# A change to a kernel

A Trainium2 kernel in raw Bass. Each change is traced through the code before it is run; then its result is given, and at the end why.

## The inputs

From the reference program:

~~~python
D_MODEL = 1024
BATCH = 1
SEQ = 512
DEPTH = 2
DEC_BATCH = 8
DEC_SEQ = 8
PAST_LEN = 4096
PAGE_SIZE = 128
N_A_LAYERS = DEPTH // 2
N_B_LAYERS = DEPTH - N_A_LAYERS
D_RNN = D_MODEL
RG_BLOCKS = 8
RG_BLOCK_W = D_RNN // RG_BLOCKS
CONV_W = 4
RG_C = 8.0
HEAD_DIM = 64
N_HEADS = D_MODEL // HEAD_DIM
N_KV_HEADS = 4
GROUP = N_HEADS // N_KV_HEADS
WINDOW = 128
ROPE_THETA = 10000.0
N_KEYS = 128
N_EXPERTS = N_KEYS * N_KEYS
PEER_HEADS = 8
PEER_TOPK = 16
D_KEY = 256
PEER_CHUNK = 128
EPS = 1e-6
kernel_name = 'yoco_rglru_swa_sink_peer_step'
_drawn_inputs = setup_inputs
def setup_inputs(seed: int = 0) -> dict:
    key = jax.random.key(seed)
    ks = jax.random.split(key, 32)
    f32 = jnp.float32
    def nrm(k, shape, scale):
        return jax.random.normal(k, shape, f32) * scale
    def gain(k, shape):
        return 1.0 + 0.02 * jax.random.normal(k, shape, f32)
    na, nb = N_A_LAYERS, N_B_LAYERS
    a0 = jax.random.uniform(ks[10], (na, D_RNN), f32, 0.9, 0.999)
    return {
        'x_prompt': nrm(ks[0], (BATCH, SEQ, D_MODEL), 1.0),
        'x_sample': nrm(ks[1], (DEC_BATCH, DEC_SEQ, D_MODEL), 1.0),
        'state_conv': nrm(ks[2], (na, DEC_BATCH, CONV_W - 1, D_RNN), 1.0),
        'state_h': nrm(ks[3], (na, DEC_BATCH, D_RNN), 0.5),
        'cache_k': nrm(ks[4], (DEC_BATCH, WINDOW, N_KV_HEADS, HEAD_DIM), 1.0),
        'cache_v': nrm(ks[5], (DEC_BATCH, WINDOW, N_KV_HEADS, HEAD_DIM), 1.0),
        'rg_norm': gain(ks[6], (na, D_MODEL)),
        'rg_w_in': nrm(ks[7], (na, D_MODEL, 2 * D_RNN), D_MODEL ** -0.5),
        'rg_conv_w': nrm(ks[8], (na, CONV_W, D_RNN), CONV_W ** -0.5),
        'rg_conv_b': nrm(ks[9], (na, D_RNN), 0.02),
        'rg_wa': nrm(ks[11], (na, RG_BLOCKS, RG_BLOCK_W, RG_BLOCK_W), RG_BLOCK_W ** -0.5),
        'rg_ba': nrm(ks[12], (na, D_RNN), 0.02),
        'rg_wx': nrm(ks[13], (na, RG_BLOCKS, RG_BLOCK_W, RG_BLOCK_W), RG_BLOCK_W ** -0.5),
        'rg_bx': nrm(ks[14], (na, D_RNN), 0.02),
        'rg_lambda': jnp.log(a0) - jnp.log1p(-a0),
        'rg_w_out': nrm(ks[15], (na, D_RNN, D_MODEL), D_RNN ** -0.5),
        'kv_norm': gain(ks[16], (D_MODEL,)),
        'w_kv': nrm(ks[17], (D_MODEL, 2 * N_KV_HEADS * HEAD_DIM), D_MODEL ** -0.5),
        'attn_norm': gain(ks[18], (nb, D_MODEL)),
        'w_q': nrm(ks[19], (nb, D_MODEL, N_HEADS * HEAD_DIM), D_MODEL ** -0.5),
        'sinks': nrm(ks[20], (nb, N_HEADS), 1.0),
        'w_o': nrm(ks[21], (nb, N_HEADS * HEAD_DIM, D_MODEL), (N_HEADS * HEAD_DIM) ** -0.5),
        'ffn_norm': gain(ks[22], (DEPTH, D_MODEL)),
        'peer_wq': nrm(ks[23], (DEPTH, D_MODEL, PEER_HEADS * D_KEY), D_MODEL ** -0.5),
        'peer_subkeys': nrm(ks[24], (DEPTH, 2, N_KEYS, D_KEY // 2), (D_KEY // 2) ** -0.5),
        'peer_u': nrm(ks[25], (DEPTH, N_EXPERTS, D_MODEL), D_MODEL ** -0.5),
        'peer_v': nrm(ks[26], (DEPTH, N_EXPERTS, D_MODEL), 0.1),
        'final_norm': gain(ks[27], (D_MODEL,)),
    }
def setup_inputs(seed=0):
    import zlib
    import numpy as np
    out = dict(_drawn_inputs(seed))
    spreads = {}
    factors = {'rg_ba': 8.0,
     'rg_bx': 7.859,
     'kv_norm': 2.856,
     'attn_norm': 8.0,
     'sinks': 12.006,
     'ffn_norm': 5.47,
     'final_norm': 9.624}
    for name, (base, spread) in spreads.items():
        noise = np.random.default_rng([zlib.crc32(name.encode()), seed]).standard_normal(out[name].shape)
        drawn = base * np.exp(spread * noise) if base else spread * noise
        out[name] = __import__('jax').numpy.asarray(drawn.astype(out[name].dtype))
    for name, factor in factors.items():
        out[name] = (out[name] * factor).astype(out[name].dtype)
    return out
~~~

## The kernel

This version passes the check below. Parts that the changes do not touch are left out, as marked.

~~~python
from contextlib import ExitStack
import concourse.bass as bass
from concourse import mybir
F32 = mybir.dt.float32
F32R = mybir.dt.float32r
U32 = mybir.dt.uint32
ALU = mybir.AluOpType
ACT = mybir.ActivationFunctionType
X = mybir.AxisListType.X
P = 128
D = 1024
NC = D // P
# ... lines 13 to 22 left out
KEYS = 128
# ... lines 24 to 36 left out
PAIRS = sum(n * w for _, n, w in PAIR_ROWS)
# ... lines 38 to 51 left out
P_SKS = P_SINK + NH
P_SK = P_SKS + 1
P_N = P_SK + 4 * KEYS
# ... lines 55 to 124 left out
        self.eng, self.sem, self.n = eng, sem, 0
# ... lines 126 to 142 left out
def decoder(nc, xin, consts, params, wts, wv, stconv, kcT, kc, vc, uT, u, v,
            yT, convP, hOut, kNew, vNewP, vNewS, kKeep, vKeep, convS, gate_dram, s_dram):
    with ExitStack() as ctx:
        sems = {}
        def sem(name):
            if name not in sems:
                sems[name] = ctx.enter_context(nc.semaphore(name))
            return sems[name]
        ps = ctx.enter_context(nc.psum_tensor("ps", [P, 8, 512], F32))
# ... lines 152 to 154 left out
        prm = base.take("prm", [P, P_N])
        rinv = base.take("rinv", [P, T])
        ones = base.take("ones", [P, P])
# ... lines 158 to 276 left out
        ACC, SCS, TURN, IOTA = 6, 6, 6, 7
        OUT, OUTS_B = 6, 7
# ... lines 279 to 284 left out
        def _(spq):
            for h in range(2):
                spq.dma_start(xT[:, 4 * h:4 * h + 4], xin[:, 4 * h:4 * h + 4]).then_inc(sem(f"x_loaded{h}"), 16)
            spq.dma_start(prm[:, :], params).then_inc(sem("params_loaded"), 16)
# ... lines 289 to 359 left out
            spq.wait_ge(sem("row_used"), after("row_used", 0, GATH))
# ... lines 361 to 383 left out
        def _(pool):
            pool.memset(eps[:, 0:1], EPS)
            pool.memset(ones[:, :], 1.0 / D).then_inc(sem("ones_ready"), 1)
# ... lines 387 to 448 left out
                    pool.wait_ge(sem("row_used"), after("row_used", l, k - ROWS + 1))
# ... lines 450 to 471 left out
        def _(act):
            def square(s):
# ... lines 474 to 477 left out
                    act.wait_ge(sem("row_used"), after("row_used", l, GATH))
# ... lines 479 to 495 left out
                if not s:
                    act.wait_ge(sem("ones_ready"), 1)
                    act.activation(eps[:, 1:2], eps[:, 0:1], ACT.Sqrt)
                    act.wait_ge(sem("params_loaded"), 16)
# ... lines 500 to 510 left out
            def rg_lru():
                square(0)
                act.activation(sp[:, 0], prm[:, P_LAM:P_LAM + NC], ACT.Exp, scale=-1.0
# ... lines 514 to 539 left out
                for k, (d0, dst, bias) in enumerate(((D_A, rg, P_BA), (D_X, ig, P_BX))):
                    take_gate(k)
                    for f in range(NC):
                        act.wait_ge(sem("tile_done"), d0 + f + 1)
                        act.activation(two(dst[:, f]), halves(dbank(d0 + f)), ACT.Sigmoid,
                                       bias=prm[:, bias + f:bias + f + 1]).then_inc(sem("d_free"), 1)
# ... lines 546 to 600 left out
            def hidden(l):
# ... lines 602 to 605 left out
                def copy_slots(t):
                    act.wait_ge(sem("turned"), after("turned", l, t + 1))
                    act.activation(slotT[:, :, t * P:(t + 1) * P],
                                   ps[:, TURN, 0:3 * P].rearrange("p (a t) -> p a t", a=3),
# ... lines 610 to 652 left out
                        act.wait_ge(sem("row_used"), after("row_used", l, S0))
# ... lines 654 to 674 left out
                        act.wait_ge(sem("row_used"), after("row_used", l, S0 + S1))
# ... lines 676 to 742 left out
        def _(dve):
# ... lines 744 to 757 left out
            def norm_apply(off, k, lag=2):
                for c in range(NC + lag):
                    if c < NC:
                        dve.scalar_tensor_tensor(xn[:, c], xT[:, c], prm[:, off + c:off + c + 1],
# ... lines 762 to 772 left out
            def rg_lru():
                dve.wait_ge(sem("params_loaded"), 16)
# ... lines 775 to 792 left out
                for f in range(NC):
# ... lines 794 to 798 left out
                    for k in range(CW):
                        w = prm[:, P_CW + k * NC + f:P_CW + k * NC + f + 1]
                        for o, i in zip(outs, tap(k)):
                            if k == 0:
                                ins = dve.tensor_scalar(o, i, w, prm[:, P_CB + f:P_CB + f + 1],
# ... lines 804 to 822 left out
                chain.did(dve.tensor_tensor(ah0[:, :, :], starts,
                                            prm[:, P_H0:P_H0 + NC * NB].rearrange("p (c b) -> p c b", c=NC),
# ... lines 825 to 902 left out
            def experts(l):
                rows_done = 0
                def dots(n):
                    nonlocal rows_done
                    for k in range(rows_done, min(rows_done + n, GATH)):
# ... lines 908 to 913 left out
                        if k == S0 + S1 + S0:
                            dve.wait_ge(sem("phid_ready"), after("phid_ready", l, 2))
                            chain.did(dve.tensor_tensor(phid[:, S0:], phid[:, S0:], pgate[:, S0:], ALU.mult))
                            dve.wait_ge(sem("row_used"), after("row_used", l, k))
                            chain.did(dve.tensor_copy(accS0[:, :], wide(ACC)))
# ... lines 919 to 924 left out
                                                     accum_out=phid[:, c:c + 1]).then_inc(sem("row_used"), 1)
                        elif c in (0, S0):
                            dve.tensor_scalar(wide(ACC), row, phid[:, c:c + 1], None, ALU.mult
                                              ).then_inc(sem("row_used"), 1)
                        else:
                            dve.wait_ge(sem("row_used"), after("row_used", l, k))
                            dve.scalar_tensor_tensor(wide(ACC), row, phid[:, c:c + 1], wide(ACC), ALU.mult, ALU.add
                                                     ).then_inc(sem("row_used"), 1)
# ... lines 933 to 1124 left out
                dve.wait_ge(sem("row_used"), after("row_used", l, GATH))
                dve.tensor_copy(accS1[:, :], wide(ACC)).then_inc(sem("a_copied"), 1)
                dve.wait_ge(sem("fold_done"), l + 1)
                dve.tensor_tensor(xT[:, :, TP:T], xT[:, :, TP:T], ps[:, ACC, :].rearrange("p (c t) -> p c t", c=NC),
# ... lines 1129 to 1148 left out
            def attention():
# ... lines 1150 to 1164 left out
                def scale_max(k, u):
# ... lines 1166 to 1181 left out
                    sk = prm[:, P_SINK + kv * GRP:P_SINK + (kv + 1) * GRP]
# ... lines 1183 to 1206 left out
                    ins.then_inc(sem("o_copied"), 1)
                def sample_scale(k, h):
                    dve.wait_ge(sem("p_scores"), k + 1)
                    chain.did(dve.scalar_tensor_tensor(
                        pss[:, 4 * h:4 * h + 4],
                        sbank(k).rearrange("p b (j k) -> p (b j) k", j=2)[:, :, 0:WIN + TS], HD ** -0.5,
                        atc[:, C_MS - C_COS:C_MS - C_COS + WIN + TS].unsqueeze(1).broadcast_to([P, NB // 2, WIN + TS]),
                        ALU.mult, ALU.add))
                    chain.settle()
                    dve.memset(mark[:, :], 0.0).then_inc(sem("pmax"), 1)
                def sample_max():
                    chain.did(dve.tensor_reduce(smS[:, 0], pss[:, :, :], X, ALU.max))
                    chain.settle()
                    chain.did(dve.tensor_scalar(smS[:, 0], smS[:, 0], prm[:, P_SKS:P_SKS + 1], None, ALU.max))
                    chain.settle()
                    chain.did(dve.tensor_scalar(smS[:, 3], smS[:, 0], -1.0, prm[:, P_SKS:P_SKS + 1], ALU.mult, ALU.add))
                    chain.settle()
                    dve.tensor_tensor(pss[:, :, :], pss[:, :, :],
                                      smS[:, 0].unsqueeze(2).broadcast_to([P, NB, WIN + TS]), ALU.subtract
                                      ).then_inc(sem("smax"), 1)
                def sample_normalise():
                    dve.wait_ge(sem("sexp"), 2)
                    chain.did(dve.tensor_reduce(smS[:, 4], pss[:, :, :], X, ALU.add))
                    chain.settle()
                    chain.did(dve.tensor_tensor(smS[:, 4], smS[:, 4], smS[:, 3], ALU.add))
                    chain.settle()
                    chain.did(dve.reciprocal(smS[:, 5], smS[:, 4]))
                    chain.settle()
                    dve.tensor_tensor(pss[:, :, :], pss[:, :, :],
                                      smS[:, 5].unsqueeze(2).broadcast_to([P, NB, WIN + TS]), ALU.mult
                                      ).then_inc(sem("s_ready"), 1)
                def sample_keep(bb):
                    dve.wait_ge(sem("s_out"), bb + 1)
                    for g in range(GRP):
                        e = g % 2
                        ins = dve.tensor_copy(
                            ob[e * HD:(e + 1) * HD, :, TP:T].rearrange("p (k c) (b s) -> p c b k s", k=NKV, b=NB)
                            [:, g // 2, 4 * bb:4 * bb + 4],
                            ps[0:HD, OUTS_B, :].rearrange("p (b k g s) -> p g b k s", b=4, k=NKV, g=GRP)[:, g])
                        if g < GRP - 1:
                            chain.did(ins)
                    ins.then_inc(sem("s_kept"), 1)
                def item(k):
                    if S_ITEM <= k < S_ITEM + 2:
                        sample_scale(k, k - S_ITEM)
                    else:
                        scale_max(k, k if k < S_ITEM else k - 2)
                for k in items_due(-1):
                    item(k)
                for u in range(UNITS):
                    normalise(u)
                    for k in items_due(u):
                        item(k)
                    if u:
                        keep(u - 1)
                    if u == EXP_AT - 1:
                        sample_max()
                    if u == SUM_AT_UNIT:
                        sample_normalise()
                    if u == KEEP_AT:
                        sample_keep(0)
                keep(UNITS - 1)
                sample_keep(1)
                dve.wait_ge(sem("s_kept"), 2)
                dve.wait_ge(sem("o_copied"), UNITS)
                chain.settle()
                dve.memset(mark[:, :], 0.0).then_inc(sem("x_whole"), NC)
                for c in range(NC):
                    low_half(X_O, c)
                add_residual(D_O, 3)
                dve.wait_ge(sem("d_free"), D_PQ1)
                dve.memset(mark[:, :], 0.0).then_inc(sem("x_ready"), 1)
            rg_lru()
            for l, (s, off) in enumerate(((1, N_F0), (3, N_F1))):
                if l == 1:
                    attention()
                norm_stats(s)
                norm_apply(off, (X_F0, X_F1)[l])
                experts(l)
            norm_stats(4)
# ... lines 1287 to 1295 stand in the diff
                    chunks = (0, NC - 2, NC - 1)
                for c in chunks:
                    if c or not s:
                        pe.wait_ge(sem("sq_ready"), SQ[s] + c + 1)
                    for h in range(2):
                        ins = pe.matmul(ps[:, 4 + h, 0:H2], ones[:, :], xn[:, c, h * H2:(h + 1) * H2],
                                        start=(c == 0), stop=(c == NC - 1))
                ins.then_inc(sem("sum_done"), 1)
            def project_tile(w, d, xk=None):
                pe.wait_ge(sem("w_split"), splits_made(w))
                if d >= 2:
                    pe.wait_ge(sem("d_free"), d - 1)
                a, b = high[:, w % 2], low[:, 2 + w % 2]
                for c in range(NC):
                    if xk is not None:
                        pe.wait_ge(sem("xl_ready"), xk * NC + c + 1)
                    for j, (m, x) in enumerate(((a, xh), (a, xl), (b, xh))):
                        for h in range(2):
                            ins = pe.matmul(ps[:, dbank(d) + h, 0:H2], m[:, c], x[:, c, h * H2:(h + 1) * H2],
                                            start=(c == 0 and j == 0), stop=(c == NC - 1 and j == 2))
                ins.then_inc(sem("tile_done"), 1)
            def project(w0, d0, n, k):
                for f in range(n):
                    project_tile(w0 + f, d0 + f, None if f else k)
            def rg_gates(w, d0):
                pe.wait_ge(sem(f"w_loaded{w % 2}"), 16 * loads_made(w))
                for f in range(NC):
                    d = d0 + f
                    pe.wait_ge(sem("xc_ready"), f + 1)
                    pe.wait_ge(sem("d_free"), d - 1)
                    for h in range(2):
                        ins = pe.matmul(ps[:, dbank(d) + h, 0:H2], raw[:, w % 2, f],
# ... lines 1328 to 1340 stand in the diff
                    for f in range(OUTS):
                        for j, (w, x) in enumerate(((outH, xh), (outH, xl), (outL, xh))):
                            for h in range(2):
                                ins = pe.matmul(ps[:, dbank(D_OUT + f) + h, 0:H2], w[:, f, c],
                                                x[:, c, h * H2:(h + 1) * H2],
                                                start=(c == 0 and j == 0), stop=(c == NC - 1 and j == 2))
                        if c == NC - 1:
                            ins.then_inc(sem("tile_done"), 1)
                for f in range(OUTS, NC):
                    project_tile(W_OUT + f, D_OUT + f)
            def experts(l):
                w0, d0 = (W_PQ0, W_PQ1)[l], (D_PQ0, D_PQ1)[l]
                def scores(j):
                    pe.wait_ge(sem("d_free"), d0 + j + 1)
                    if j >= 2:
                        pe.wait_ge(sem("sc_copied"), after("sc_copied", l, j - 1))
                    sk = prm[:, P_SK + (2 * l + j % 2) * KEYS:P_SK + (2 * l + j % 2 + 1) * KEYS]
                    for i, t in enumerate((*EARLY, LATE)):
                        ins = pe.matmul(ps[:, 4 + j % 2, i * KEYS:(i + 1) * KEYS], qT[:, j % 6, t * P:(t + 1) * P], sk,
                                        start=True, stop=True)
                    ins.then_inc(sem("sc_done"), 1)
                def sample_scores(q):
                    if q:
                        pe.wait_ge(sem("scS_read"), after("scS_read", l, q))
                    for j in range(4 * q, 4 * q + 4):
                        e, a = j // 2 % 2, j % 2
                        sk = prm[:, P_SK + (2 * l + a) * KEYS:P_SK + (2 * l + a + 1) * KEYS]
                        ins = pe.matmul(ps[e * SMP:(e + 1) * SMP, SCS, a * KEYS:(a + 1) * KEYS],
                                        qT[:, j % 6, TP:T], sk, start=True, stop=True)
                    ins.then_inc(sem("ss_done"), 1)
                def up(m):
                    pe.wait_ge(sem("lo_ready"), after("lo_ready", l, m + 1))
                    if m >= 2:
                        pe.wait_ge(sem("g_up"), after("g_up", l, m - 1))
                    a, b = high[:, (m + 2) % 3], low[:, m % 4]
                    for c in range(NC):
                        for k, (w, x) in enumerate(((a, xh), (a, xl), (b, xh))):
                            ins = pe.matmul(ps[:, m % 2, 0:DN], w[:, c], x[:, c, 0:DN],
                                            start=(c == 0 and k == 0), stop=(c == NC - 1 and k == 2))
                    ins.then_inc(sem("mm_done"), 1)
                def sparse_x():
                    for e in range(2):
                        for c in range(NC):
                            pe.matmul(ps[e * SMP:(e + 1) * SMP, XS0 + c // 4, (c % 4) * P:(c % 4 + 1) * P],
                                      xn[:, c, TP:T], ident, start=True, stop=True)
                    pe.wait_ge(sem("sc_copied"), after("sc_copied", l, 2 * PH))
                    for c in range(NC):
                        ins = pe.matmul(ps[:, XS1 + c // 4, (c % 4) * P:(c % 4 + 1) * P],
                                        xn[:, c, DN:TP], ident, start=True, stop=True)
                    ins.then_inc(sem("xs_done"), 1)
                def turn(t):
                    pe.wait_ge(sem("slots"), after("slots", l, t + 1))
                    if t:
                        pe.wait_ge(sem("slot_ready"), after("slot_ready", l, t))
                    for a in range(3):
                        ins = pe.transpose(ps[:, TURN, a * P:(a + 1) * P], slot[:, t % 2, a], ident)
                    ins.then_inc(sem("turned"), 1)
                def gates(g):
                    pe.wait_ge(sem("hot"), after("hot", l, g + 1))
                    if g >= 2:
                        pe.wait_ge(sem("g_copied"), after("g_copied", l, g - 1))
                    else:
                        pe.wait_ge(sem("row_used"), after("row_used", l, S0))
                    for i in range(4):
                        k = (4 * g + i) % HOTS
                        ins = pe.matmul(ps[:, 2 + g % 2, i * P:(i + 1) * P], hotB[:, k], hotA[:, k],
                                        start=True, stop=True)
                    ins.then_inc(sem("g_done"), 1)
                def down(n):
                    m = KEYS + n
                    pe.wait_ge(sem("vlo_ready"), after("vlo_ready", l, n + 1))
                    pe.wait_ge(sem("h_split"), after("h_split", l, n + 1))
                    vh = high[:, (m + 2) % 3].rearrange("p c d -> p (c d)")
                    vl = tile_low(m).rearrange("p c d -> p (c d)")
                    for c in (0, 2, 1):
                        if n == 0:
                            if c == 0:
                                pe.wait_ge(sem("g_copied"), after("g_copied", l, DN // 4))
                            elif c == 2:
                                pe.wait_ge(sem("g_up"), after("g_up", l, KEYS))
                            else:
                                pe.wait_ge(sem("row_used"), after("row_used", l, S0 + S1))
                        for i, (h, w) in enumerate(((hh, vh), (hh, vl), (hl, vh))):
                            for d in range(2):
                                ins = pe.matmul(ps[:, YC[c] + d, :], h[:, n % 3, c * P:(c + 1) * P],
                                                w[:, d * 512:(d + 1) * 512], start=(n == 0 and i == 0),
                                                stop=(n == KEYS - 1 and i == 2))
                    ins.then_inc(sem("mm_done"), 1)
                def prompt_sum(c):
# ... lines 1430 to 1435 stand in the diff
                        ins = pe.matmul(ps[:, ACC, c * SMP:(c + 1) * SMP], accS0[:, c * P:(c + 1) * P], fold,
                                        start=True, stop=True)
                    ins.then_inc(sem("fold_done"), 1)
                    for k in range(NC):
                        if k >= 4:
                            pe.wait_ge(sem("y_added"), after("y_added", l, k - 2))
                        for c in range(4):
                            src = ytok[:, c, k * P:(k + 1) * P] if c < ND else accS1[:, k * P:(k + 1) * P]
                            ins = pe.transpose(ps[:, (2, 3, 0, 1)[k % 4], c * P:(c + 1) * P], src, ident)
                        ins.then_inc(sem("y_turned"), 1)
                        if k == 0:
                            pe.wait_ge(sem("sq_ready"), SQ[2 * l + 2] + 1)
                            for c in range(NC):
                                pe.matmul(ps[:, SUMS, 0:SMP], ones[:, :], xn[:, c, TP:T],
                                          start=(c == 0), stop=(c == NC - 1))
                        if k >= 5:
                            prompt_sum(k - 5)
                    for c in range(NC - 5, NC):
                        ins = prompt_sum(c)
                    ins.then_inc(sem("sum_done"), 1)
# ... lines 1456 to 1461 stand in the diff
                        scores(f - 1)
                    if f and f % 4 == 0:
                        sample_scores(f // 4 - 1)
                up(0)
                scores(2 * PH - 1)
                sample_scores(PH // 2 - 1)
                up(1)
                sparse_x()
                for m in range(2, KEYS):
                    up(m)
                    if m in TURN_T:
                        turn(TURN_T.index(m))
                    for g in groups_of(m):
                        gates(g)
                for n in range(KEYS):
# ... lines 1477 to 1482 stand in the diff
                    m = min(P, T - t * P)
                    for c in range(NC):
# ... lines 1485 to 1491 stand in the diff
                    n, kv = divmod(u, NKV)
                    ks = max(0, n - 1) * WIN
                    lo = 0 if n else WIN
                    for g in range(GRP):
                        ins = pe.matmul(sbank(k)[:, g // 2, (g % 2) * 256 + lo:(g % 2 + 1) * 256],
                                        qR[:, kv * GRP + g, n * WIN:(n + 1) * WIN],
                                        kR[:, kv, ks:(n + 1) * WIN], start=True, stop=True)
                    return ins
                def sample_scores(k, h):
                    if h == 0:
                        pe.wait_ge(sem("qS_ready"), 1)
                        pe.wait_ge(sem("kc_loaded"), 16)
                    for b in range(4 * h, 4 * h + 4):
                        for kv in range(NKV):
                            o = sbank(k)[32 * kv:32 * kv + 32, b // 2 % 2, (b % 2) * 256:(b % 2) * 256 + WIN + TS]
                            q = qS[:, b, kv * GRP:(kv + 1) * GRP].rearrange("p g s -> p (g s)")
                            pe.matmul(o[:, 0:WIN], q, kc_sb[:, b, kv], start=True, stop=True)
                            ins = pe.matmul(o[:, WIN:], q, kR[:, kv, TP + b * TS:TP + (b + 1) * TS],
                                            start=True, stop=True)
                    return ins
                def item(k):
                    if k >= 2:
                        pe.wait_ge(sem("pmax"), k - 1)
                    if S_ITEM <= k < S_ITEM + 2:
                        ins = sample_scores(k, k - S_ITEM)
                    else:
                        ins = scores(k, k if k < S_ITEM else k - 2)
                    ins.then_inc(sem("p_scores"), 1)
                def turn(u):
                    pe.wait_ge(sem("p_ready"), u + 1)
                    if u:
                        pe.wait_ge(sem("prT_ready"), u)
                    if u in (TURN_AT + 1, TURN_AT + 2):
                        pe.wait_ge(sem("pssT_ready"), u - TURN_AT)
                    for kb in range(2):
                        for g in range(GRP):
                            ins = pe.transpose(ps[:, 2 + kb, g * P:(g + 1) * P],
                                               pr[:, u % PRS, g, kb * WIN:(kb + 1) * WIN], ident)
                    ins.then_inc(sem("pturn"), 1)
                def mix(u):
                    n, kv = divmod(u, NKV)
                    pe.wait_ge(sem("prT_ready"), u + 1)
                    if u:
                        pe.wait_ge(sem("o_copied"), u)
                    kbs = (0, 1) if n else (1,)
                    for kb in kbs:
                        ins = pe.matmul(ps[0:HD, OUT, :], vtok[:, n - 1 + kb, kv * HD:(kv + 1) * HD],
                                        prT[:, u % 2, 4 * kb:4 * kb + 4].rearrange("p g q -> p (g q)"),
                                        start=(kb == kbs[0]), stop=(kb == 1))
                    ins.then_inc(sem("p_out"), 1)
                def sample_turn(part, u):
                    if part == 0:
                        pe.wait_ge(sem("s_ready"), 1)
                    pe.wait_ge(sem("prT_ready"), u + 1)
                    for b in range(NB):
                        o = ps[0:(P, TS)[part], 2 + b // 4, (b % 4) * P:(b % 4 + 1) * P]
                        ins = pe.transpose(o, pss[:, b, (0, WIN)[part]:(WIN, WIN + TS)[part]], ident)
                    ins.then_inc(sem("sturn"), 1)
                def sample_mix(b):
                    if b == 0:
                        pe.wait_ge(sem("pssT_ready"), 2)
                        pe.wait_ge(sem("vc_loaded"), 16)
                        pe.wait_ge(sem("vnew_loaded"), 16 * NB)
                    elif b == 4:
                        pe.wait_ge(sem("s_kept"), 1)
                    for kv in range(NKV):
                        o = ps[0:HD, OUTS_B, (b % 4) * P + 32 * kv:(b % 4) * P + 32 * kv + 32]
                        pe.matmul(o, vc_sb[:, b, kv * HD:(kv + 1) * HD], pssT[:, b, 32 * kv:32 * kv + 32],
                                  start=True, stop=False)
                        ins = pe.matmul(o, vnew[:, b, kv * HD:(kv + 1) * HD], pssN[:, b, 32 * kv:32 * kv + 32],
                                        start=False, stop=True)
                    if b % 4 == 3:
                        ins.then_inc(sem("s_out"), 1)
                for k in items_due(-1):
                    item(k)
# ... lines 1567 to 1572 stand in the diff
                    if u in (TURN_AT, TURN_AT + 1):
                        sample_turn(u - TURN_AT, u)
# ... lines 1575 to 1580 stand in the diff
            outputs()
            for l in range(2):
                if l == 1:
                    attention()
                sum_squares((1, 3)[l])
                experts(l)
def _shape_constants():
    import numpy as np
    c = np.zeros((P, C_N), np.float32)
    c[:, C_ID:C_ID + P] = np.eye(P)
    c[:, C_IOTA:C_IOTA + P] = np.arange(P)
    half = HD // 2
    inv = np.float32(10000.0) ** (-np.arange(half, dtype=np.float32) / np.float32(half))
    pos = np.concatenate([np.arange(TP), np.tile(4096 + np.arange(TS), NB)]).astype(np.float32)
    ang = (inv[:, None] * pos[None, :]).astype(np.float32).astype(np.float64)
    cos, sin = np.cos(ang), np.sin(ang)
    c[:, C_COS:C_COS + T] = np.tile(cos, (4, 1))
    c[:, C_SIN:C_SIN + T] = np.concatenate([-sin, sin, -sin, sin])
    q = np.arange(P)[:, None]
    k = np.arange(WIN)[None, :]
    c[:, C_MP:C_MP + WIN] = np.where(k > q, 0, BIG)
    c[:, C_MP + WIN:C_MP + 2 * WIN] = np.where(k <= q, 0, BIG)
    s = q % TS
    c[:, C_MS:C_MS + WIN] = np.where(k > s, 0, BIG)
    c[:, C_MS + WIN:C_MS + WIN + TS] = np.where(np.arange(TS)[None, :] <= s, 0, BIG)
    c[:, C_FOLD:C_FOLD + SMP] = np.tile(np.eye(SMP), (2, 1))
    return c
def kernel(**inputs):
    import numpy as np
    import concourse.bacc as _bacc
    from concourse import mybir as _mybir
    from concourse.bass_utils import run_bass_kernel_spmd as _run
    a = {k: np.asarray(v) for k, v in inputs.items()}
    def chunks(vec):
        return vec.reshape(-1, P).T
    def tiles(w):
        return w.reshape(NC, P, -1, P).transpose(2, 1, 0, 3)
    xin = np.concatenate([a["x_prompt"].reshape(TP, D), a["x_sample"].reshape(NB * TS, D)])
    xin = xin.T.reshape(NC, P, T).transpose(1, 0, 2)
    gains = np.concatenate([a["rg_norm"].ravel(), a["ffn_norm"][0], a["kv_norm"], a["attn_norm"].ravel(),
                            a["ffn_norm"][1], a["final_norm"]])
    h0 = a["state_h"][0].reshape(NB, NC, P).transpose(2, 1, 0).reshape(P, NC * NB)
    sinks = a["sinks"].ravel()
    subkeys = a["peer_subkeys"].transpose(3, 0, 1, 2).reshape(P, 4 * KEYS)
    params = np.concatenate([
        chunks(gains), chunks(a["rg_conv_w"].ravel()), chunks(a["rg_conv_b"].ravel()),
        chunks(a["rg_ba"].ravel()), chunks(a["rg_bx"].ravel()), chunks(a["rg_lambda"].ravel()), h0,
        np.broadcast_to(sinks, (P, NH)), np.repeat(sinks, TS).reshape(P, 1), subkeys], axis=1)
    w_kv = a["w_kv"]
    wts = np.concatenate([
        tiles(a["rg_w_in"][0]), a["rg_wa"][0].transpose(1, 0, 2)[None], a["rg_wx"][0].transpose(1, 0, 2)[None],
        tiles(a["rg_w_out"][0]), tiles(a["peer_wq"][0]), tiles(w_kv[:, :NKV * HD]), tiles(a["w_q"][0]),
        tiles(a["w_o"][0]), tiles(a["peer_wq"][1])])
    arrays = {
        "xin": xin, "consts": _shape_constants(), "params": params, "wts": wts,
        "wv": w_kv[:, NKV * HD:].reshape(NC, P, NKV * HD).transpose(1, 0, 2),
        "stconv": a["state_conv"][0].reshape(NB, CW - 1, NC, P).transpose(3, 2, 0, 1).reshape(P, NC * NB, CW - 1),
        "kcT": a["cache_k"].transpose(3, 0, 2, 1),
        "kc": a["cache_k"].reshape(NB, WIN, NKV * HD),
        "vc": a["cache_v"].reshape(NB, WIN, NKV * HD).transpose(1, 0, 2),
        "uT": a["peer_u"].reshape(2, KEYS, KEYS, NC, P).transpose(0, 1, 4, 3, 2).reshape(2, KEYS, P, D),
        "u": a["peer_u"].reshape(2 * KEYS * KEYS, D),
        "v": a["peer_v"].reshape(2 * KEYS * KEYS, D),
    }
    arrays = {k: np.ascontiguousarray(x) for k, x in arrays.items()}
    outs = {
        "yT": (P, NC, T), "convP": (P, NC, CW - 1), "hOut": (P, NC, 1 + NB), "kNew": (HD, NKV, WIN + NB * TS),
        "vNewP": (P, NKV * HD), "vNewS": (NB * TS, NKV * HD), "kKeep": (NB, WIN - TS, NKV * HD),
        "vKeep": (NB, WIN - TS, NKV * HD), "convS": (P, NC * NB, CW - 1),
    }
    nc = _bacc.Bacc("TRN2", target_bir_lowering=False, num_devices=1)
    f32 = _mybir.dt.float32
    args = [nc.dram_tensor(k, x.shape, _mybir.dt.from_np(x.dtype), kind="ExternalInput").ap()
            for k, x in arrays.items()]
    args += [nc.dram_tensor(k, s, f32, kind="ExternalOutput").ap() for k, s in outs.items()]
    args.append(nc.dram_tensor("gate_dram", (2, NGB, P, KEYS * GB), f32, kind="Internal").ap())
    args.append(nc.dram_tensor("s_dram", (2, NA, P, TP), f32, kind="Internal").ap())
    decoder(nc, *args)
    r = _run(nc, [arrays], core_ids=[0]).results[0]
    y = r["yT"].transpose(2, 1, 0).reshape(T, D)
# ... lines 1661 to 1669 left out
~~~

## The check

Each version is built for the chip and then run in the instruction-level simulator with its race detector on. The run must end, and the outputs must be finite and agree with the reference within bounds. A version can fail by a data race, a semaphore race, a deadlock, NaN or inf, wrong values, a read of memory that it has not written, or a refusal by the build. The simulator fills memory that was never written with NaN and refuses most reads of bytes that still belong to an earlier tile.

## Change 1, to the kernel above

~~~diff
--- before.py
+++ after.py
@@ -1287,9 +1287,14 @@
             norm_apply(N_FIN, None)
         @block.tensor
         def _(pe):
+            def keep_warm(n, bank):
+                for _ in range(n):
+                    pe.matmul(ps[:, bank, :], ones[:, :], prm[:, P_SK:P_SK + 4 * KEYS], start=True, stop=True)
             def sum_squares(s):
                 if s == 0:
                     pe.wait_ge(sem("ones_ready"), 1)
+                    for _ in range(24):
+                        pe.matmul(ps[:, 6, 0:P], ones[:, :], ones[:, :], start=True, stop=True)
                     chunks = range(NC)
                 else:
                     pe.wait_ge(sem("sq_added"), SUMMED * (SUM_AT[s] + 1))
@@ -1328,13 +1333,18 @@
                                         xc[:, f, h * H2:(h + 1) * H2], start=True, stop=True)
                     ins.then_inc(sem("tile_done"), 1)
             def inputs():
+                pe.wait_ge(sem("params_loaded"), 16)
+                keep_warm(7, 6)
                 project(W_IN, D_IN, NC, X_IN)
                 for f in range(NC):
+                    if f == 6:
+                        keep_warm(4, 6)
                     project_tile(W_GATE[f], D_GATE[f])
                     if f < 2:
                         rg_gates((W_A, W_X)[f], (D_A, D_X)[f])
             def outputs():
                 pe.wait_ge(sem("d_free"), D_OUT)
+                keep_warm(2, 6)
                 pe.wait_ge(sem("out_split"), OUTS)
                 for c in range(NC):
                     pe.wait_ge(sem("xl_ready"), X_OUT * NC + c + 1)
@@ -1430,6 +1440,7 @@
                     pe.wait_ge(sem("sq_ready"), SQ[2 * l + 2] + c + 2)
                     return pe.matmul(ps[:, SUM, :], ones[:, :], xn[:, c, 0:TP], start=(c == 0), stop=(c == NC - 1))
                 def residual():
+                    keep_warm(2, TURN + 1)
                     pe.wait_ge(sem("y_copied"), after("y_copied", l, 3))
                     pe.wait_ge(sem("a_copied"), after("a_copied", l, 1))
                     for c in range(NC):
@@ -1456,6 +1467,7 @@
                 if l == 0:
                     pe.wait_ge(sem("consts_loaded"), 16)
                 pe.matmul(iotaP, ident, iota, start=True, stop=True).then_inc(sem("iota_ready"), 1)
+                keep_warm(7 if l == 0 else 6, ACC)
                 for f in range(2 * PH):
                     project_tile(w0 + f, d0 + f, None if f else (X_F0, X_F1)[l])
                     if f:
@@ -1477,6 +1489,7 @@
                     down(n)
                 residual()
             def attention():
+                keep_warm(6, 5)
                 project(W_K, D_K, 2, X_KV)
                 pe.wait_ge(sem("wv_loaded"), 16)
                 for t in range(TT):
@@ -1485,7 +1498,9 @@
                         ins = pe.matmul(ps[0:m, 4 + t // 2, (t % 2) * 256:(t % 2 + 1) * 256],
                                         xn[:, c, t * P:t * P + m], wv_sb[:, c], start=(c == 0), stop=(c == NC - 1))
                 ins.then_inc(sem("v_done"), 1)
+                keep_warm(2, OUTS_B)
                 project(W_Q, D_Q, NC, X_AT)
+                keep_warm(5, OUTS_B)
                 pe.wait_ge(sem("roped"), 2 + NC)
                 pe.wait_ge(sem("v_ready"), 1)
                 def scores(k, u):
@@ -1567,6 +1582,8 @@
                 for u in range(UNITS):
                     for k in items_due(u):
                         item(k)
+                    if u < 2:
+                        keep_warm(3 - u, OUTS_B)
                     turn(u)
                     if u:
                         mix(u - 1)
@@ -1575,6 +1592,7 @@
                     if u >= MIX_AT:
                         sample_mix(u - MIX_AT)
                 mix(UNITS - 1)
+                keep_warm(3, 5)
                 project(W_O, D_O, NC, X_O)
             sum_squares(0)
             inputs()
~~~

### Trace

1. The hunks, in order.
- `keep_warm(n, bank)`: n fp32 matmuls of `ones[:, :]` by `prm[:, P_SK:P_SK + 4 * KEYS]` into all 512 columns of one bank. It has no wait and no increment.
- `sum_squares(0)`: 24 matmuls into bank 6, columns 0 to 127.
- `inputs`: a wait on `params_loaded`, then 7 into bank 6, and 4 more at f == 6.
- `outputs`: 2 into bank 6.
- `residual`: 2 into `TURN + 1`, which is bank 7.
- `experts`: 7 or 6 into `ACC`, which is bank 6.
- `attention`: 6 into bank 5 at its start, 2 and 5 into `OUTS_B` (bank 7), 3 and 2 into bank 7 at u = 0 and 1, and 3 into bank 5 before W_O.

2. Operands. `prm` is `[P, P_N]` with `P_N = P_SK + 4 * KEYS`, so the slice is exactly the last 512 columns and fills one 2 KiB bank. The Trainium skill's PSUM page allows a matmul output of at most one bank, so the size is legal. `ones` is written by `pool.memset(ones[:, :], 1.0 / D).then_inc(sem("ones_ready"), 1)`, and PE waits on `ones_ready` before its first use. `prm` arrives with `params_loaded` reaching 16, which `inputs` now waits for before the first `keep_warm`. That DMA depends on nothing that PE does later in the printed lines. Operand reads are covered.

3. Bank 6 in the opening. Do the 24 matmuls, or the 7, 4 and 2, meet a reader? `sum_squares(0)` sums into banks `4 + h`. The readers of bank 6 that are named are SCS, TURN, ACC and OUT, all in experts or attention. The `project_tile` banks come from `dbank`, whose definition is left out; `pe.wait_ge(sem("d_free"), d - 1)` precedes tile d. In `outputs` the new lines follow `pe.wait_ge(sem("d_free"), D_OUT)`, so earlier tiles have been freed in any case. No printed reader conflicts there.

4. `experts(l)`, bank 6. For l = 0 any tile in it before `outputs` was freed behind the wait on `d_free` at D_OUT, and the earlier PE matmuls in it complete in program order. `sample_scores(0)` later starts with `start=True`, so it overwrites the warm-up values in its columns. For l = 1 the last reader is `keep(UNITS - 1)` on DVE, reading OUT. DVE waits `dve.wait_ge(sem("o_copied"), UNITS)` before `x_whole`, from which X_O is made, and PE's `project(W_O, D_O, NC, X_O)` waits on `xl_ready` for X_O. That chain closes the question, though the ACT and DVE lines between are left out.

5. `residual`, bank 7. The added line stands first:
`keep_warm(2, TURN + 1)`
`pe.wait_ge(sem("y_copied"), after("y_copied", l, 3))`
`pe.wait_ge(sem("a_copied"), after("a_copied", l, 1))`
Who still owns bank 7 here? IOTA is 7, but there is a larger user: `wide(ACC)`. DVE accumulates a gathered row into it, and copies it by `dve.tensor_copy(accS1[:, :], wide(ACC)).then_inc(sem("a_copied"), 1)`. The width follows from `accS1[:, k * P:(k + 1) * P]` with k up to 7, which is 1024 fp32 values per partition, or 4096 bytes. A bank holds 512 fp32 values. With ACC = 6 and eight banks, `wide(ACC)` must therefore cover banks 6 and 7, although its definition is left out.

6. Could something order the copy before the two matmuls? PE's last waits before `residual` are those of `down(KEYS - 1)`: `vlo_ready` and `h_split`; the n == 0 trip also waited on `g_copied`, `g_up` and `row_used` at S0 + S1. `row_used` at S0 + S1 is reached before the accumulating rows have all run: the rows after it are the `wide(ACC)` ones, up to GATH. On DVE the copy comes after `dve.wait_ge(sem("row_used"), after("row_used", l, GATH))`, and the next line is `dve.wait_ge(sem("fold_done"), l + 1)`. `fold_done` is incremented inside `residual`, after the new matmuls. So nothing that DVE issues after that wait can release a PE wait before `residual`. The copy's own only printed signal is `a_copied`, and PE waits for it two lines too late. Who increments `h_split` and `vlo_ready` is left out, but no printed line makes either depend on `a_copied`.

7. The consequence for l = 0. PE issues two 512-column matmuls with `start=True` on bank 7 over all 128 partitions while DVE may be accumulating into, or copying from, the same bank. If PE comes first, columns 512 to 1023 of `accS1` become warm-up sums, and the residual is wrong. If they coincide, it is a bank collision: the Trainium skill's PSUM page says that the hardware does not arbitrate between a TensorE write and a VectorE access to one bank and quadrant. Even where DVE happens to finish first, the two accesses have no order. This is met in both layers.

8. Would another order hold by PE's own queue? The Trainium skill's architecture page says engines synchronise only through semaphores, so PE program order orders nothing against DVE. Before the change, the first PE write after the downs was the fold into bank ACC, behind both waits. The finding stands.

9. `attention` start, `keep_warm(6, 5)`. PE has just finished `prompt_sum` into SUM and the SUMS group, and signalled `sum_done`; no wait for the reader of those sums precedes the new writes. If SUM or SUMS is bank 5, this is a second race. Their numbers are left out, so it stays open. YC banks were freed by `y_copied`.

10. Attention, bank 7. After `v_done` the V results sit in banks 4 to 6 (`4 + t // 2`, T = 576 giving five t), so bank 7 is separate. Experts' readers of bank 7 preceded `a_copied`, and the X_KV projection followed the norm. `sample_mix` uses bank 7 from MIX_AT, in PE order, with `start=True` per region. At u = 0 and 1 the warm-ups precede it if MIX_AT is 2 or more; that constant is left out.

11. `keep_warm(3, 5)` at the end. Bank 5 may hold scores read by `scale_max`. `mix(UNITS - 1)` waits on `prT_ready` at UNITS, which follows `turn`'s `p_ready` at UNITS, hence the maxima of the prompt units. Sample items were read earlier. This seems ordered.

12. Weighing. Step 5's write to bank 7 is unordered with the DVE copy and accumulation on every schedule. It comes first in layer 0, ahead of the possible race of step 9. The race detector should report it as PSUM accesses from PE and DVE. Wrong values are the secondary effect. The forecast is a data race at `keep_warm(2, TURN + 1)`.

Verdict before the run: it fails with a data race (chance of passing: 7 in 100).

### Result

The version failed with a data race.

~~~text
PsumBankConflict: PSUM bank conflict (core 0): DVE READ(ps) and the earlier PE WRITE(ps) both use PSUM bank 7, partitions 0-31, and nothing orders them: the earlier instruction is PE instruction #7894 and engine DVE is only synchronized with PE instructions through #7892.
Prior Instruction I-27047 :  PE Matmult out=[dt.float32@ps_set+3584:[[4096, 128], [1, 512]]] in=[dt.float32@prm_51_set+193:[[705, 128], [1, 512]], dt.float32@ones_53_set:[[128, 128], [1, 128]]] start_tensor_calc=True stop_tensor_calc=True tile_size=(128, 128) tile_position=(0, 0) 
Current Instruction I-14523 : DVE TensorCopy wait:S[row_used]>=384 out=[dt.float32@accS1_129_set:[[1024, 128], [1, 1024]]] in=[dt.float32@ps_set+3072:[[4096, 128], [1, 1024]]]  update:S[a_copied]++1
~~~

## Trying a fix

Steps 5 to 7 found this fault. The later DVE TensorCopy, waiting for `row_used` at 384 and incrementing `a_copied`, reads 1024 values from `ps` offset 3072, banks 6 and 7. PE #7894 wrote bank 7 at 3584, unordered. Step 9's write to bank 5 likely repeats the slip.

~~~diff
--- before.py
+++ after.py
@@ -1441,7 +1441,7 @@
                     return pe.matmul(ps[:, SUM, :], ones[:, :], xn[:, c, 0:TP], start=(c == 0), stop=(c == NC - 1))
                 def residual():
+                    pe.wait_ge(sem("a_copied"), after("a_copied", l, 1))
                     keep_warm(2, TURN + 1)
                     pe.wait_ge(sem("y_copied"), after("y_copied", l, 3))
-                    pe.wait_ge(sem("a_copied"), after("a_copied", l, 1))
                     for c in range(NC):
                         ins = pe.matmul(ps[:, ACC, c * SMP:(c + 1) * SMP], accS0[:, c * P:(c + 1) * P], fold,
@@ -1490,4 +1490,5 @@
                 residual()
             def attention():
+                pe.wait_ge(sem("xl_ready"), X_KV * NC + 1)
                 keep_warm(6, 5)
                 project(W_K, D_K, 2, X_KV)
~~~

Waiting for `a_copied` before `keep_warm(2, TURN + 1)` puts the DVE copy first in both layers, and both original waits still precede the fold. At the start of attention, the `xl_ready` wait is one that `project(W_K, D_K, 2, X_KV)` already needs, and the normalised data likely follows every read of the sums. No count changes, and the two waits are put ahead only of other waits and of `keep_warm`, which has no increment, so a new deadlock is unlikely. The remaining risk is another warm-up bank whose reader is left out, later than the reported point. A pass is likely. Chance of passing: 85 in 100.

The patched version passed the check.

The run confirms that the warm-ups in `residual()` are safe behind `a_copied` for the checker; it was not run on a chip. That hunk cures the reported fault, but the pair of matmuls no longer overlaps that wait. The second hunk guesses at the left-out SUM and SUMS. No run tested it alone, so it may only add order, and the six warm-ups now start only after the first `xl_ready` count of X_KV.

## Why change 1 failed

The deciding rule is the PSUM rule of step 7, and the message names bank 7, partitions 0-31: a TensorE write and a VectorE read of one bank and quadrant must be ordered, whether or not they coincide, and here nothing orders them; on a chip the hardware does not arbitrate between them. Before the change, the fold into bank 6 was PE's first printed write after the downs, behind both waits. A chip could be harmed too (not run): by a collision if the two accesses meet, or by warm-up sums in half of `accS1` if PE comes first.

The trace in hindsight. Steps 5 and 6 decided it, and they hold: the accumulator covers two banks, and the wait for its copy stood after the new writes.

Step 7's "DVE may be accumulating into" bank 7, which step 12 repeats as certain ("copy and accumulation on every schedule"), is not shown; the message names only the copy.

Step 9's possible race on bank 5 rested on the left-out SUM and SUMS. The patched version adds a wait at that place as well, so its pass does not tell whether there was a race. Steps 3, 4, 10 and 11 leaned partly on left-out lines such as `dbank`, `keep` and MIX_AT.

To carry over. When filler matmuls are added to a spare-looking PSUM bank, find every view that spans that bank, a two-bank accumulator included, and check that the last access to it by another engine is ordered before the filler, by a wait on PE or through a chain of waits, and that the next such access is ordered after it.
